# A change to a kernel

A Trainium2 kernel in raw Bass. Each change is traced through the code before it is run; then its result is given, and at the end why.

## The inputs

From the reference program:

~~~python
D_MODEL = 1024
BATCH = 1
SEQ = 256
DEPTH = 1
HEAD_DIM = 64
SWA_HEADS = 8
SWA_KV_HEADS = 2
SWA_WINDOW = 128
SWA_BLOCK = 128
RNN_WIDTH = D_MODEL
RNN_BLOCKS = 16
RNN_BLOCK_WIDTH = RNN_WIDTH // RNN_BLOCKS
RNN_CONV = 4
RGLRU_C = 8.0
MOBA_HEADS = 8
MOBA_BLOCK = 256
MOBA_TOPK = 3
NUM_BUCKETS = 32
MAX_DISTANCE = 2048
D_FF = 2816
FFN_CONV = 3
RMS_EPS = 1e-6
NEG_INF = -1e30
N_BRANCH = 3
SWA_Q = SWA_HEADS * HEAD_DIM
SWA_KV = SWA_KV_HEADS * HEAD_DIM
MOBA_W = MOBA_HEADS * HEAD_DIM
IN_WIDTHS = (SWA_Q, SWA_KV, SWA_KV, RNN_WIDTH, RNN_WIDTH, MOBA_W, MOBA_W, MOBA_W, N_BRANCH * D_MODEL)
IN_OFFSETS = tuple(sum(IN_WIDTHS[:i + 1]) for i in range(len(IN_WIDTHS) - 1))
D_IN = sum(IN_WIDTHS)
D_MIX = SWA_Q + RNN_WIDTH + MOBA_W
DEPTH_2 = 2
MEM_LEN = 256
CONV_D = D_MODEL
CONV_K = 31
N_HEADS = 8
V_DIM = 2 * HEAD_DIM
QK_D = N_HEADS * 2 * HEAD_DIM
ATTN_D = N_HEADS * V_DIM
Q_BLOCK = 128
N_BUCKETS = 32
MAX_DISTANCE_2 = 128
POOL_WINDOWS = (2, 4, 8, 16)
X_HEADS = 4
def setup_inputs(seed=0):
    out = dict(first_inputs(seed))
    for name, value in second_inputs(seed + 1).items():
        if name != "x":
            out[name + "_2"] = value
    return out
def setup_inputs(seed=0):
    import zlib
    import numpy as np
    out = dict(_drawn_inputs(seed))
    spreads = {}
    factors = {'norm_mix': 5.022,
     'norm_ffn': 2.702,
     'qnorm_a': 8.0,
     'knorm_a': 8.0,
     'sinks': 8.0,
     'rnn_conv_b': 7.56,
     'rnn_gate_a_b': 8.0,
     'rnn_gate_x_b': 8.0,
     'qnorm_c': 8.0,
     'knorm_c': 8.0,
     'ffn_conv_b': 6.599,
     'conv_dw_b_2': 2.894,
     'conv_ln_b_2': 6.385,
     'attn_lam_2': 5.036}
    for name, (base, spread) in spreads.items():
        noise = np.random.default_rng([zlib.crc32(name.encode()), seed]).standard_normal(out[name].shape)
        drawn = base * np.exp(spread * noise) if base else spread * noise
        out[name] = __import__('jax').numpy.asarray(drawn.astype(out[name].dtype))
    for name, factor in factors.items():
        out[name] = (out[name] * factor).astype(out[name].dtype)
    return out
~~~

## The kernel

This version passes the check below. Parts that the changes do not touch are left out, as marked.

~~~python
import math
from contextlib import ExitStack
import concourse.bass as bass
from concourse import mybir
F32 = mybir.dt.float32
F32R = mybir.dt.float32r
ALU = mybir.AluOpType
ACT = mybir.ActivationFunctionType
AX_X = mybir.AxisListType.X
P = 128
T = 256
TT = T // P
D = 1024
NF = D // P
# ... lines 15 to 20 stand in the diff
CONV_K = 31
RNN_K = 4
FFN_K = 3
LAYERS = 2
UNIT_KT = 4
COLS = 256
RAW = 6
# ... lines 28 to 32 left out
W_IN_1 = dict(qa=(0, 512), ka=(512, 128), va=(640, 128), xr=(768, 1024), yr=(1792, 1024), qc=(2816, 512),
# ... lines 34 to 36 left out
ROW_TILES = []
# ... lines 38 to 40 left out
        at = 0
# ... lines 42 to 60 left out
def plan(stop=None):
    S = []
# ... lines 63 to 69 left out
    def add(kind, **k):
        S.append((kind, k))
    def gemm(w, col, kts, x, evac, ft0=0, form="F", cols=COLS, side=(), src=None, **k):
# ... lines 73 to 76 left out
        for j in range(n):
            nk = min(per, kts - j * per)
# ... lines 79 to 92 left out
        for kind, k in S:
# ... lines 94 to 96 left out
        for kind, k in S:
# ... lines 98 to 100 left out
        for kind, k in S:
# ... lines 102 to 109 left out
    def split(buf, gen, src, fts=NF, ft0=0, **k):
# ... lines 111 to 158 left out
        if cfg in ("swa", "moba"):
# ... lines 160 to 181 left out
        pending.append(dict(key=key, form=form, v=xv[0], **k))
# ... lines 183 to 201 left out
    for n in range(3, NF):
        first, second, sums = mod_vector(n, initial, 2 * n)
        first_mods += [first, on_pe.pop(0), second] + behind
        behind = [sums]
    first_mods += on_pe + behind + [("mod_sum", dict(first=0, count=2 * NF, s=initial))]
    S += first_mods[:8]
    add("params", part=0)
# ... lines 209 to 214 stand in the diff
    x_stats("b1x")
    add("adapt", key="b1h", rstd="b1x", shift=0, scale=1, norm="norm_mix", after=None, v=0)
    def z1(name, j, evac, form="F", cols=COLS, **k):
        gemm("w_in", W_IN_1[name][0] + j * COLS, NF, ("H", "b1h"), evac, form=form, cols=cols, **k)
    waiting, normed = [], []
    def qk_units(name, n, dst, gain):
        for j in range(n):
            s = new_stat()
            normed.append(s)
            b = len(normed) % 2
            k = dict(dst=dst, ft=2 * j, b=b, before=normed[-3] if len(normed) > 2 else None)
# ... lines 226 to 231 left out
            waiting.append(dict(dst=dst, ft=2 * j, gain=gain, s=s, b=b))
# ... lines 233 to 280 left out
    def mod_slots(chunks):
        slots, behind = [], []
        for n in chunks:
            s = new_stat()
            first, second, sums = mod_vector(n, s, 0)
            slots += [[first], [second] + behind]
            behind = [sums, ("mod_sum", dict(first=2 * n, count=2, s=s))]
        return slots + [behind]
    add("hankel", which=0, l=0, after=None)
    xy, swa_in, moba_in = collect(inputs_xy), collect(inputs_swa), collect(inputs_moba)
    moba_in = spread(moba_in, attention("swa", 4))
    moba_in.append(("hankel", dict(which=1, l=0, after=("scores", "swa", 3))))
    xr_units = 1 + max(i for i, (kind, _) in enumerate(xy) if kind == "evac_xr")
    S += xy[:xr_units]
    def oa_part():
        split("G", "oa", "qa", fts=4)
        merge_ab()
    oa = collect(oa_part)
    moba = attention("moba", 4)
    first = len(moba) * 3 // 7
    rest = xy[xr_units:] + swa_in + moba_in + spread(oa, moba[:first])
    rest = spread(rest, rnn_slots())
    rest += spread(collect(merge_b), moba[first:])
# ... lines 304 to 307 left out
    begin = [i for i, (kind, _) in enumerate(rest) if kind == "unit"][20]
# ... lines 309 to 355 left out
    def mixer(l):
# ... lines 357 to 371 left out
        def queries_pool():
            after = readers.get("G")
# ... lines 374 to 432 left out
    def cross(l):
# ... lines 434 to 443 left out
        heads = attention(f"cross{l}", 4)
# ... lines 445 to 475 left out
def build(nc, a, out, scratch, marks, final, stop=None):
    steps, splits, raws, stat_before = plan(stop)
    ctx = ExitStack()
    sb = lambda name, shape, dt=F32: ctx.enter_context(nc.sbuf_tensor(name, shape, dt))
    RAWB = sb("raw_weights", [P, RAW, UNIT_KT, COLS])
    WH, WL = sb("weights_hi", [P, SPLIT, UNIT_KT, COLS], F32R), sb("weights_lo", [P, SPLIT, UNIT_KT, COLS], F32R)
    X, Y = sb("x_res", [P, NF, T]), sb("y", [P, NF, T])
    SQ = sb("squares", [P, NF, T])
    RX, RY, RQ = sb("rstd_x", [P, T]), sb("rstd_y", [P, T]), sb("rstd_q", [P, 2, T])
    RT = sb("rstd_tok", [P, TT])
    ASQ = sb("small_squares", [P, 2, 2, T])
    CT = sb("param_cols", [P, NCOLS])
    HALFB = sb("half_gate_bias", [P, 2 * NF])
# ... lines 489 to 495 stand in the diff
    HH, HL = sb("h_hi", [P, NF, T], F32R), sb("h_lo", [P, NF, T], F32R)
    def overlay(**shapes):
        with ExitStack() as c:
            return {n: c.enter_context(nc.sbuf_tensor(n, *(s if isinstance(s, tuple) else (s,)), F32)
                                       if not isinstance(s, tuple) else nc.sbuf_tensor(n, s[0], s[1]))
                    for n, s in shapes.items()}
    R = F32R
    o_set = overlay(rows=[P, len(ROW_TILES), P], xtok=[P, TT, D], onehot=[33, 3, LINE], relb=[33, 24],
                    lines=[8, 3, LINE], lamb=[P, LAYERS * 4 * HD], lamp=[P, LAYERS * 2, HD], lams=[P, LAYERS * 2],
# ... lines 505 to 522 left out
    RT8 = sb("adapt_gain", [P, NF])
    MGS = {"b1": SQ[:], "m": o_m["pu"][:]}
    last_x = max([k["v"] for kind, k in steps if kind == "residual"], default=0)
    n_pairs = 1 + max([k["id"] for kind, k in steps if kind.startswith("evac")], default=-1)
    last_pairs = [p for p in (n_pairs - 2, n_pairs - 1) if p >= 0]
    GP = ctx.enter_context(nc.psum_tensor("gemm_ps", [P, 2, 2, 512], F32))
    PB = ctx.enter_context(nc.psum_tensor("misc_ps", [P, 4, 512], F32))
    GPF = GP[:].rearrange("p a b c -> p (a b c)")
    PBF = PB[:].rearrange("p a b -> p (a b)")
    STAT = PB[:, 3, :]
# ... lines 533 to 539 stand in the diff
        "pe_setup", "pool_setup"]
    sems = {n: ctx.enter_context(nc.semaphore(n)) for n in names}
    count = {}
    def up(name, reached=None, by=1):
        count[name] = count.get(name, 0) + by
        if reached is not None:
            marks[reached] = (name, count[name])
        return count[name]
    def mark(reached, name):
        marks[reached] = (name, count[name])
    def at(*reached):
        assert reached in marks or not final, reached
        return marks.get(reached, (None, 1))[1]
# ... lines 553 to 563 left out
    BUF = {"x": X, "y": Y, "qa": o_b1["qa"], "ka": o_b1["ka"], "qc": o_b1["qc"], "kc": o_b1["kc"], "va": o_b1["va"],
# ... lines 565 to 578 left out
    def att(cfg, i):
        if cfg in ("swa", "moba"):
# ... lines 581 to 583 left out
            return dict(maps=2, q=[q[64 * m:64 * m + 64, i, :] for m in (0, 1)],
                        k=[k[64 * m:64 * m + 64, kt, :] for m in (0, 1)],
                        v=[[v[:, b, vcol(m):vcol(m) + HD] for b in (0, 1)] for m in (0, 1)],
                        hank=o_b1["hank1"], head=[2 * i, 2 * i + 1], E=o_b1["e1"][:, i % 2], PT=o_b1["pt1"], o=q[:, i, :],
                        causal=True, pack="pair", hname=("hank", 0 if cfg == "swa" else 1, 0))
        l = int(cfg[-1])
        if cfg[:4] == "diff":
            q, k, v = o_m["q"], o_m["k"], o_m["v"]
            return dict(maps=2, q=[q[64 * m:64 * m + 64, i, :] for m in (0, 1)],
                        k=[k[64 * m:64 * m + 64, i, :] for m in (0, 1)],
                        v=[[v[:, b, i * P:(i + 1) * P] for b in (0, 1)]], hank=o_m["hank2"], head=[i, i],
                        E=o_m["e2"], PT=o_m["pt2"], o=q[:, i, :], causal=True, pack="diff", hname=("hank", 2, l))
        q, k, v = o_c["xq"], o_c["xk"], o_c["xv"]
        return dict(maps=1, q=[[q[:, 2 * i + f, :] for f in (0, 1)]], k=[[k[:, 2 * i + f, :] for f in (0, 1)]],
                    v=[[v[:, b, (2 * i + f) * P:(2 * i + f + 1) * P] for b in (0, 1)] for f in (0, 1)],
                    hank=None, E=o_c["e3"], PT=o_c["pt3"], o=q[:, 2 * i:2 * i + 2, :], causal=False, pack="cross",
                    hname=None)
    def scores_at(c, qt, m, nk):
        return PB[:, qt, 0:nk] if c["maps"] == 1 else PB[:, m, P * qt:P * qt + nk]
# ... lines 603 to 606 left out
    def ready_of(k):
        src, f, gen = k["src"], k["f"], k["gen"]
# ... lines 609 to 627 left out
    def _(sp):
        c_cols = bass.AP(tensor=a["c"].tensor, offset=a["c"].offset, ap=[[1, P], [P, NF]])
        sp.dma_start(o_set["c_cols"][:], c_cols, allow_slow_non_contiguous=True).then_inc(sems["c_in"], 16)
        up("c_in", ("c_in",), by=16)
        src = {"norm_mix": a["norm_mix"], "norm_ffn": a["norm_ffn"], "b_mod": a["b_mod"],
# ... lines 633 to 640 left out
        def load_rows(tiles, sem, mark):
            for i in tiles:
                for name, at_, n in ROW_TILES[i][1]:
                    if name == "qk_gain":
                        for j, g in enumerate(("qnorm_a", "knorm_a", "qnorm_c", "knorm_c")):
                            for h in range(2):
                                sp.dma_start(o_set["rows"][at_ + j:at_ + j + 1, i, h * HD:(h + 1) * HD], a[g]).then_inc(sems["rows_in2"], 16)
                                up("rows_in2", by=16)
                        continue
                    ap = src[name]
                    first = used.get(name, 0)
                    used[name] = first + n
                    flat = bass.AP(tensor=ap.tensor, offset=ap.offset + first * P, ap=[[P, n], [1, P]])
                    sp.dma_start(o_set["rows"][at_:at_ + n, i, :], flat).then_inc(sems[sem], 16)
                    up(sem, mark, by=16)
        for u in raws:
            r = u["raw"]
            if r == RAW:
                sp.dma_start(IDENT[:], a["ident"]).then_inc(sems["ident_in"], 16)
                up("ident_in", ("ident",), by=16)
# ... lines 661 to 668 stand in the diff
                load_rows(range(1, len(ROW_TILES)), "rows_in2", ("rows2",))
            if r >= RAW:
                sp.wait_ge(*done(("free", r - RAW)))
            w = W_DRAM[u["w"]](u).rearrange("(k p) n -> p k n", p=P)
            if u["src"] == "mod":
                sp.dma_start(mod_raw(r), w[:, :, u["col"]:u["col"] + P]).then_inc(sems[f"raw_landed{r % RAW}"], 16)
                up(f"raw_landed{r % RAW}", ("landed", r), by=16)
                continue
            w = w[:, u["kt0"]:u["kt0"] + u["nkt"], :]
            dst = RAWB[:, r % RAW, 0:u["nkt"], :] if u["src"] == "dup" else unit_of(RAWB, r % RAW, u)
            sem = f"raw_landed{r % RAW}"
            if u["src"] == "dup":
                for g in range(4):
                    c = u["col"] + (g // 2) * HD
                    sp.dma_start(dst[:, :, g * HD:(g + 1) * HD], w[:, :, c:c + HD]).then_inc(sems[sem], 16)
                    up(sem, ("landed", r), by=16)
            else:
                sp.dma_start(dst, w[:, :, u["col"]:u["col"] + u["cols"]]).then_inc(sems[sem], 16)
                up(sem, ("landed", r), by=16)
        sp.wait_ge(sems["act_setup"], at("otok"))
        sp.dma_start(out[0].rearrange("(t p) d -> p t d", p=P), o_o["otok"][:]).then_inc(sems["y_out"], 16)
        sp.wait_ge(sems["y_out"], up("y_out", by=16))
    @block.tensor
    def _(pe):
        state = dict(att=None, scores=None)
# ... lines 694 to 696 left out
        def pe_unit(u):
# ... lines 698 to 705 left out
            ps = GP[:, u["pair"] % 2, :, :]
# ... lines 707 to 723 left out
        def pe_window(k):
            ps, u, g = STAT.rearrange("p (a t) -> p a t", a=2), BUF["pt"], k["g"]
            stat_free(k["s"])
            pe.wait_ge(*done(("tm", "pt", k["l"], g * COLS)))
            pe.wait_ge(sems["windows_in"], at("win", k["l"]))
# ... lines 729 to 734 left out
        def pe_params(k):
            if k["part"] == 0:
                pe.wait_ge(sems["ident_in"], at("ident"))
                pe.wait_ge(sems["rows_in"], at("rows"))
# ... lines 739 to 746 left out
        def pe_turn_x(k):
            pe.wait_ge(sems["x_in"], at("xtok"))
# ... lines 749 to 775 left out
        def pe_bias(k):
            pe.wait_ge(sems["bias_in"], at("bias_in"))
# ... lines 778 to 784 left out
        def pe_stat(k):
            squares = o_c["msq"] if k["key"].endswith("cm") else SQ
            stat_free(k["s"])
            pe.wait_ge(sems["vec_setup"], at("ones"))
# ... lines 789 to 801 left out
        def pe_rstd_cols(k):
            stat_free(k["s"])
            src = o_c["rm"] if k["key"].endswith("cm") else RX
            pe.wait_ge(sems["act_norm"], at("rstd", k["key"]))
            for t in range(TT):
                mm = pe.transpose(STAT[:, t * P:(t + 1) * P], src[:, t * P:(t + 1) * P], IDENT[:])
            mm.then_inc(sems["pe_norm"], 1)
            up("pe_norm", ("rt_ps", k["s"]))
        def pe_qk_norm(k):
            stat_free(k["s"])
            pe.wait_ge(sems["act_drain"], at("asq", k["dst"], k["ft"]))
            pe.wait_ge(sems["consts_in"], at("consts"))
            mm = pe.matmul(STAT[:, :], HEADS[:], ASQ[:, k["b"]].rearrange("p a t -> p (a t)"), start=True, stop=True)
            mm.then_inc(sems["pe_norm"], 1)
            up("pe_norm", ("stat", k["s"]))
# ... lines 817 to 828 stand in the diff
            elif k["cfg"][:4] == "diff":
                pe.wait_ge(sems["vec_drain"], at("fm", "q", int(k["cfg"][-1]), k["i"] // 2 * 2))
            else:
                pe.wait_ge(sems["vec_drain"], at("fm", "xq", int(k["cfg"][-1]), 2 * k["i"]))
                pe.wait_ge(sems["vec_drain"], at("fm", "xk", int(k["cfg"][-1]), 6))
            for qt in range(2):
                nk = P * (qt + 1) if c["causal"] else T
                for m in range(c["maps"]):
                    ps = scores_at(c, qt, m, nk)
                    if c["pack"] == "cross":
                        for f in (0, 1):
# ... lines 840 to 847 stand in the diff
            c, m = att(k["cfg"], k["i"]), k["m"]
            pe.wait_ge(sems["vec_attn"], at("probs", k["cfg"], k["i"]))
            if m:
                pe.wait_ge(sems["act_attn"], at("pt", k["cfg"], k["i"], 0))
            elif state["att"] is not None:
                pe.wait_ge(sems["vec_attn"], at("o_raw", *state["att"]))
                if state["att"][0][:4] == "diff":
                    pe.wait_ge(sems["act_attn"], at("o_sq", *state["att"]))
            for kb in (0, 1):
                for qt in ((0, 1) if kb == 0 or c["pack"] == "cross" else (1,)):
                    at_ = qt * P if kb == 0 else 2 * P + (qt * P if c["pack"] == "cross" else 0)
                    mm = pe.transpose(TURN[:, at_:at_ + P], c["E"][:, qt, m, kb * P:(kb + 1) * P], IDENT[:])
            mm.then_inc(sems["pe_attn"], 1)
            up("pe_attn", ("turned", k["cfg"], k["i"], m))
        def pe_pv(k):
            c = att(k["cfg"], k["i"])
            pe.wait_ge(sems["act_attn"], at("pt", k["cfg"], k["i"], 1 if c["pack"] == "pair" else 0))
            if c["pack"] == "cross":
                pe.wait_ge(*done(("tm", "xv", int(k["cfg"][-1]), k["i"] * COLS)))
            elif k["cfg"][:4] != "diff":
                pe.wait_ge(*done(("tm", {"swa": "va", "moba": "vc"}[k["cfg"]], 0)))
            PT = c["PT"]
# ... lines 870 to 879 left out
            mm.then_inc(sems["pe_attn"], 1)
            up("pe_attn", ("o_ps", k["cfg"], k["i"]))
            state["att"] = (k["cfg"], k["i"])
        def pe_subln(k):
            stat_free(k["s"])
            pe.wait_ge(sems["act_attn"], at("o_sq", k["cfg"], k["i"]))
            mm = pe.matmul(STAT[:, :], ONES[:], ASQ[:, k["i"] // 2 % 2].rearrange("p a t -> p (a t)"), start=True,
                           stop=True)
            mm.then_inc(sems["pe_attn"], 1)
            up("pe_attn", ("stat", k["s"]))
        def pe_rnn_gate(k):
            stat_free(k["s"])
            pe.wait_ge(sems["vec_rnn"], at("xc", k["f"]))
            pe.wait_ge(sems["blocks_in"], at("blocks"))
            pe.wait_ge(sems["pool_setup"], at("bd_zero"))
# ... lines 895 to 913 left out
        def pe_mem_turn(k):
            pe.wait_ge(sems["mem_in"], at("memt", k["l"]))
            if state["att"] is not None:
                pe.wait_ge(sems["vec_attn"], at("o_raw", *state["att"]))
                if state["att"][0][:4] == "diff":
                    pe.wait_ge(sems["act_attn"], at("o_sq", *state["att"]))
# ... lines 920 to 938 left out
        parts = dict(unit=pe_unit, window=pe_window, params=pe_params, turn_x=pe_turn_x, mod=pe_mod, mod_col=pe_mod_col, bias=pe_bias, stat=pe_stat, ystat=pe_ystat,
# ... lines 940 to 942 left out
        for kind, k in steps:
# ... lines 944 to 946 left out
    def _(act):
        state = dict(rq=None)
# ... lines 949 to 987 left out
                act.copy(o_set["lines"][:, i, :], PB[0:8, i, 0:LINE]).then_inc(sems["act_setup"], 1)
# ... lines 989 to 1003 left out
        def act_adapt(k):
            for f in range(NF):
                act.wait_ge(sems["vec_norm"], at("adapted", k["key"], f))
                if k["after"] is not None:
                    act.wait_ge(sems["gemm_done"], at("unit", k["after"]))
                act.activation(HH[:, f, :], Y[:, f, :], ACT.Identity, bias=MODC[:, 8 * k["shift"] + f:8 * k["shift"] + f + 1]).then_inc(sems["act_split"], 1)
                up("act_split", ("split_hi", "H", k["key"], f))
        def act_split(k):
# ... lines 1012 to 1014 left out
            if k["after"] is not None:
                act.wait_ge(sems["gemm_done"], at("unit", k["after"]))
            src = source(k)
            c = k.get("col")
            scale = 0.5 if k.get("half") else 1.0
            act.activation(h[:, k["ft0"] + f, :], src, ACT.Copy, scale=col(c[0], c[1] + f) if c else scale).then_inc(sems["act_split"], 1)
# ... lines 1021 to 1036 left out
        def act_evac_qk(k):
# ... lines 1038 to 1043 left out
            mark(("asq", k["dst"], k["ft"]), "act_drain")
        def act_qk_norm(k):
            act.wait_ge(sems["pe_norm"], at("stat", k["s"]))
            if state["rq"] is not None:
                act.wait_ge(*done(state["rq"]))
            rstd(RQ[:].rearrange("p a t -> p (a t)"), STAT[:, :], 1.0 / HD, 0, "act_norm", ("rstd_q", k["s"]), k["s"])
            state["rq"] = ("rq_read", k["s"])
        def act_evac_v1(k):
            act.wait_ge(sems["gemm_done"], at("unit", k["last_unit"]))
            act.copy(BUF[k["dst"]][:, :, k["c0"]:k["c0"] + k["cols"]], GP[:, k["id"] % 2, :, 0:k["cols"]]).then_inc(sems["act_drain"], 1)
            up("act_drain", ("evac", k["id"]))
            mark(("tm", k["dst"], 0), "act_drain")
        def act_softmax(k):
            c = att(k["cfg"], k["i"])
            act.wait_ge(sems["vec_attn"], at("max", k["cfg"], k["i"]))
            for qt in range(2):
# ... lines 1060 to 1066 stand in the diff
                up("act_attn", ("sink_exp", k["cfg"], k["i"]))
        def act_turn(k):
            c, m = att(k["cfg"], k["i"]), k["m"]
            act.wait_ge(sems["pe_attn"], at("turned", k["cfg"], k["i"], m))
            n = 512 if c["pack"] == "cross" else 384
            act.copy(c["PT"][:, m * n:(m + 1) * n], TURN[:, 0:n]).then_inc(sems["act_attn"], 1)
            up("act_attn", ("pt", k["cfg"], k["i"], m))
        def act_pv(k):
            if k["cfg"][:4] == "diff":
                act.wait_ge(sems["pe_attn"], at("o_ps", k["cfg"], k["i"]))
                act.activation(ASQ[:, k["i"] // 2 % 2, k["i"] % 2, :], PV[:, 0:T], ACT.Square).then_inc(sems["act_attn"], 1)
                up("act_attn", ("o_sq", k["cfg"], k["i"]))
        def act_subln(k):
            act.wait_ge(sems["pe_attn"], at("stat", k["s"]))
            if state["rq"] is not None:
                act.wait_ge(*done(state["rq"]))
            rstd(RQ[:].rearrange("p a t -> p (a t)"), STAT[:, :], 1.0 / (2 * HD), 0, "act_attn", ("rstd_q", k["s"]), k["s"])
            state["rq"] = ("rq_read", k["s"])
        def act_evac_xr(k):
            act.wait_ge(sems["gemm_done"], at("unit", k["last_unit"]))
            act.wait_ge(sems["vec_rnn"], at("pads1"))
# ... lines 1088 to 1102 left out
        def act_rnn_gate(k):
# ... lines 1104 to 1108 left out
            for g in range(2):
                act.activation(o_b1["rg"][:, f % 2, g, :], STAT[:, g * T:(g + 1) * T], ACT.Tanh, scale=0.5,
                               bias=HALFB[:, 8 * g + f:8 * g + f + 1]).then_inc(sems["act_rnn"], 1)
                up("act_rnn", ("stat_read", k["s"]))
            mark(("gate_tanh", "rnn", f), "act_rnn")
        def act_rnn_in(k):
# ... lines 1115 to 1117 left out
            act.activation(o_b1["xr"][:, f, 0:T], s, ACT.Exp, scale=-1.0).then_inc(sems["act_rnn"], 1)
# ... lines 1119 to 1149 left out
        def act_up1(k):
# ... lines 1151 to 1157 left out
            act.copy(o_f1["up"][:, v, :, FFN_K - 1:], slot(k["id"])).then_inc(sems["act_drain"], 1)
# ... lines 1159 to 1161 left out
            for i in range(2):
                f = 22 * v + 2 * j + i
                act.activation(o_f1["uc"][:, j % 2, v, i, :], slot(k["id"])[:, i, :], ACT.Identity,
                               scale=col("ffn_conv_w", 44 * (FFN_K - 1) + f),
                               bias=col("ffn_conv_b", f)).then_inc(sems["act_drain"], 1)
                up("act_drain", ("evac", k["id"]))
        def act_hid_split(k):
            h = xbuf("HID", k["gen"])[0]
            src = o_f1["hf1"] if k["gen"] == "b1u" else o_f2["hf"]
# ... lines 1171 to 1215 left out
        parts = dict(setup=act_setup, params=act_params, bias=act_bias, log_exp=act_log_exp, square=act_square, rstd=act_rstd, adapt=act_adapt,
# ... lines 1217 to 1220 left out
                     hid_split=act_hid_split, conv31=act_conv31, cln_mean=act_cln_mean, cln_var=act_cln_var,
                     cln_out=act_cln_out, window=act_window, evac_pool_w=act_evac_pool_w, finish=act_finish)
        for kind, k in steps:
# ... lines 1224 to 1230 left out
    def _(dve):
# ... lines 1232 to 1255 left out
            dve.wait_ge(sems["small_in"], at("small"))
# ... lines 1257 to 1314 left out
            if u["by"] == "tensor":
# ... lines 1316 to 1343 left out
            dve.wait_ge(sems["line_out"], at("lines_out"))
# ... lines 1345 to 1352 left out
        def vec_split(k):
            h, l_ = xbuf(k["buf"], k["gen"])
            f, d = k["f"], k["ft0"] + k["f"]
            src = source(k)
# ... lines 1357 to 1393 left out
        def vec_evac_qk(k):
            dve.wait_ge(sems["act_drain"], at("asq", k["dst"], k["ft"]))
            dve.tensor_copy(BUF[k["dst"]][:, k["ft"]:k["ft"] + 2, :], slot(k["id"])).then_inc(sems["vec_drain"], 1)
            up("vec_drain", ("evac", k["id"]))
            mark(("qk_raw", k["dst"], k["ft"]), "vec_drain")
        def vec_qk_norm(k):
            d = BUF[k["dst"]][:, k["ft"]:k["ft"] + 2, :]
            dve.wait_ge(sems["act_norm"], at("rstd_q", k["s"]))
            dve.wait_ge(sems["vec_drain"], at("qk_raw", k["dst"], k["ft"]))
# ... lines 1403 to 1405 left out
        def vec_scaled(k):
            dve.wait_ge(sems["gemm_done"], at("unit", k["last_unit"]))
            dve.wait_ge(sems["act_norm"], at("rstd", k["x"][1]))
            dve.scalar_tensor_tensor(out=BUF[k["dst"]][:, k["ft"]:k["ft"] + 2, :], in0=slot(k["id"]), scalar=k["by"], in1=bc((o_c["rm"] if k["x"][0] == "M" else RX)[:]), op0=ALU.mult, op1=ALU.mult).then_inc(sems["vec_drain"], 1)
            up("vec_drain", ("evac", k["id"]))
            mark(("fm", k["dst"], k["l"], k["ft"]), "vec_drain")
        def vec_v2(k):
            dve.wait_ge(sems["gemm_done"], at("unit", k["last_unit"]))
            for t in range(TT):
                dve.tensor_scalar(BUF[k["dst"]][:, t, k["c0"]:k["c0"] + k["cols"]], GP[:, k["id"] % 2, t, 0:k["cols"]], RT[:, t:t + 1], None, ALU.mult).then_inc(sems["vec_drain"], 1)
                up("vec_drain", ("evac", k["id"]))
            mark(("tm", k["dst"], k["l"]), "vec_drain")
            for c in range(k["c0"], k["c0"] + k["cols"], COLS):
                mark(("tm", k["dst"], k["l"], c), "vec_drain")
        def vec_softmax(k):
# ... lines 1421 to 1429 stand in the diff
                i = k["i"]
                dve.wait_ge(sems["vec_attn"], at("max", k["cfg"], k["i"]))
                for qt in range(2):
                    j = slice(2 * qt, 2 * qt + 2)
                    dve.tensor_tensor(NM[:, j], NM[:, j], SINK[:, 2 * i:2 * i + 2], ALU.min).then_inc(sems["vec_attn"], 1)
                    last_min = up("vec_attn")
                dve.wait_ge(sems["vec_attn"], last_min)
                for qt in range(2):
                    j = slice(2 * qt, 2 * qt + 2)
                    dve.tensor_tensor(ES[:, j], NM[:, j], SINK[:, 2 * i:2 * i + 2], ALU.subtract).then_inc(sems["vec_attn"], 1)
                    up("vec_attn", ("max", k["cfg"], k["i"]))
                dve.wait_ge(sems["act_attn"], at("sink_exp", k["cfg"], k["i"]))
            dve.wait_ge(sems["act_attn"], at("exps", k["cfg"], k["i"]))
            js = slice(0, 4) if M == 2 else slice(0, 3, 2)
            if sink:
                dve.tensor_tensor(DEN[:], DEN[:], ES[:], ALU.add).then_inc(sems["vec_attn"], 1)
                dve.wait_ge(sems["vec_attn"], up("vec_attn"))
            dve.reciprocal(RD[:, js], DEN[:, js]).then_inc(sems["vec_attn"], 1)
            dve.wait_ge(sems["vec_attn"], up("vec_attn"))
            E = c["E"]
            if c["pack"] == "diff":
                l = int(k["cfg"][-1])
                dve.tensor_scalar(RD[:, 1:4:2], RD[:, 1:4:2], LAM[:, l:l + 1], None, ALU.mult).then_inc(sems["vec_attn"], 1)
                dve.wait_ge(sems["vec_attn"], up("vec_attn"))
                second = []
                for qt in range(2):
                    nk = P * (qt + 1)
                    dve.tensor_scalar(E[:, qt, 1, 0:nk], E[:, qt, 1, 0:nk], RD[:, 2 * qt + 1:2 * qt + 2], None, ALU.mult).then_inc(sems["vec_attn"], 1)
                    second.append(up("vec_attn"))
                for qt in range(2):
                    nk = P * (qt + 1)
                    dve.wait_ge(sems["vec_attn"], second[qt])
                    dve.scalar_tensor_tensor(out=E[:, qt, 0, 0:nk], in0=E[:, qt, 0, 0:nk], scalar=RD[:, 2 * qt:2 * qt + 1], in1=E[:, qt, 1, 0:nk], op0=ALU.mult, op1=ALU.add).then_inc(sems["vec_attn"], 1)
                    up("vec_attn", ("probs", k["cfg"], k["i"]))
            else:
                for qt in range(2):
                    nk = P * (qt + 1) if c["causal"] else T
                    for m in range(M):
                        j = 2 * qt + m
                        dve.tensor_scalar(E[:, qt, m, 0:nk], E[:, qt, m, 0:nk], RD[:, j:j + 1], None, ALU.mult).then_inc(sems["vec_attn"], 1)
                        up("vec_attn", ("probs", k["cfg"], k["i"]))
        def vec_pv(k):
            c = att(k["cfg"], k["i"])
            dve.wait_ge(sems["pe_attn"], at("o_ps", k["cfg"], k["i"]))
            if c["pack"] == "diff":
                dve.wait_ge(sems["act_attn"], at("o_sq", k["cfg"], k["i"]))
            src = PV[:, 0:T] if c["pack"] != "cross" else PV.rearrange("p (f t) -> p f t", f=2)
            dve.tensor_copy(c["o"], src).then_inc(sems["vec_attn"], 1)
# ... lines 1478 to 1480 left out
        def vec_subln(k):
            o = o_m["q"][:, k["i"] - 1:k["i"] + 1, :]
            dve.wait_ge(sems["act_attn"], at("rstd_q", k["s"]))
            dve.wait_ge(sems["vec_attn"], at("o_raw", k["cfg"], k["i"]))
            dve.scalar_tensor_tensor(out=o, in0=o, scalar=col("subln" + k["cfg"][-1]), in1=RQ[:], op0=ALU.mult,
                                     op1=ALU.mult).then_inc(sems["vec_attn"], 1)
# ... lines 1487 to 1489 left out
        def vec_pads1(k):
            dve.wait_ge(sems["vec_norm"], at("split", "H", "b1h", 7))
            dve.memset(o_b1["xr"][:, :, 0:RNN_K - 1], 0.0).then_inc(sems["vec_rnn"], 1)
            dve.wait_ge(sems["vec_rnn"], up("vec_rnn", ("pads1",)))
        def vec_pads_f1(k):
            dve.memset(o_f1["up"][:, :, :, 0:FFN_K - 1], 0.0).then_inc(sems["vec_ffn"], 1)
# ... lines 1496 to 1685 left out
        parts = dict(setup=vec_setup, params=vec_params, turn_x=vec_turn_x, mod=vec_mod, mod_sum=vec_mod_sum, adapt=vec_adapt, split=vec_split,
                     scaled_y=vec_scaled_y, residual=vec_residual, rstd_cols=vec_rstd_cols, evac_qk=vec_evac_qk, qk_norm=vec_qk_norm,
                     evac_scaled=vec_scaled, evac_v2=vec_v2, softmax=vec_softmax, pv=vec_pv, subln=vec_subln,
                     pads1=vec_pads1, pads_f1=vec_pads_f1, rnn_conv=vec_rnn_conv, rnn_in=vec_rnn_in, rnn_mult=vec_rnn_mult, evac_yr=vec_evac_yr, gelu=vec_gelu, conv31=vec_conv31, rnn_scan=vec_rnn_scan,
# ... lines 1690 to 1693 left out
        for kind, k in steps:
# ... lines 1695 to 1698 left out
            if kind in parts:
                parts[kind](k)
    @block.gpsimd
    def _(pool):
        def pool_setup(k):
            pool.dma_start(o_set["sinks_in"][:], bass.AP(tensor=a["sinks"].tensor, offset=0, ap=[[0, P], [1, 8]])).then_inc(sems["small_in"], 16)
            up("small_in", by=16)
            pool.dma_start(o_set["lamb"][:], bass.AP(tensor=a["attn_lam_2"].tensor, offset=0, ap=[[0, P], [1, LAYERS * 4 * HD]])).then_inc(sems["small_in"], 16)
            up("small_in", ("small",), by=16)
            pool.dma_start(o_set["onehot"][:], a["onehot"]).then_inc(sems["bias_in"], 16)
            up("bias_in", by=16)
            pool.dma_start(o_set["relb"][0:32, 0:16], a["rel_bias"]).then_inc(sems["bias_in"], 16)
            up("bias_in", by=16)
            pool.dma_start(o_set["relb"][0:32, 16:24], a["rel_bias_2"]).then_inc(sems["bias_in"], 16)
# ... lines 1713 to 1727 stand in the diff
                pool.dma_start(o_m["win"][:], a["windows"]).then_inc(sems["windows_in"], 16)
                up("windows_in", ("win", k["l"]), by=16)
        def pool_blocks(k):
            pool.wait_ge(sems["line_out"], at("lines_out"))
            pool.wait_ge(sems["vec_setup"], at("setup_end"))
            pool.memset(o_b1["bd"][:], 0.0).then_inc(sems["pool_setup"], 1)
            pool.wait_ge(sems["pool_setup"], up("pool_setup", ("bd_zero",)))
            for g, n in enumerate(("rnn_gate_a_w", "rnn_gate_x_w")):
                w = a[n][0].rearrange("(f two) k n -> two k f n", two=2)
                for h in range(2):
                    pool.dma_start(o_b1["bd"][h * HD:(h + 1) * HD, :, g, h * HD:(h + 1) * HD], w[h]).then_inc(sems["blocks_in"], 16)
                    up("blocks_in", ("blocks",), by=16)
        def pool_hid_split(k):
            h, l_ = xbuf("HID", k["gen"])
            src = (o_f1["hf1"] if k["gen"] == "b1u" else o_f2["hf"])[:, k["j"] % 2]
            s = slice(2 * k["j"], 2 * k["j"] + 2)
            pool.wait_ge(sems["act_ffn"], at("hid_hi", k["gen"], k["j"]))
            pool.tensor_tensor(l_[:, s, :], src, h[:, s, :], ALU.subtract).then_inc(sems["hidden_rest"], 1)
            up("hidden_rest", ("split", "HID", k["gen"], 2 * k["j"]))
            mark(("split", "HID", k["gen"], 2 * k["j"] + 1), "hidden_rest")
        def pool_mem_load(k):
# ... lines 1749 to 1755 stand in the diff
    ctx.close()
OUT_SHAPE = (1, T, D)
def shape_constants():
    import numpy as np
    def one_hot(max_distance, masked):
        d = 255 - np.arange(LINE)
        dist = np.maximum(d, 0)
        ratio = np.log(np.maximum(dist, 1).astype(np.float32) / np.float32(16)) / np.float32(math.log(max_distance / 16))
        large = np.minimum(16 + (ratio * np.float32(16)).astype(np.int32), 31)
        bucket = np.where(dist < 16, dist, large)
        o = np.zeros((33, LINE), np.float32)
        o[bucket, np.arange(LINE)] = 1.0
        o[32] = np.where(masked(d), NEG, 0.0)
        return o
    onehot = np.stack([one_hot(2048, lambda d: (d < 0) | (d >= 128)), one_hot(2048, lambda d: d < 0),
                       one_hot(128, lambda d: d < 0)], axis=1)
    heads = np.zeros((P, P), np.float32)
    heads[:HD, :HD] = heads[HD:, HD:] = 1.0
    t = np.arange(T)
    windows = []
    for w in (2, 4, 8, 16):
        behind = t[None, :] - t[:, None]
        share = (1.0 / np.minimum(t + 1, w)).astype(np.float32)
# ... lines 1779 to 1791 stand in the diff
    from concourse.bass_utils import run_bass_kernel_spmd
    arrays = {n: np.ascontiguousarray(v) for n, v in inputs.items()} | shape_constants()
    marks = {}
    for final in (False, True):
        nc = bacc.Bacc("TRN2", target_bir_lowering=False, num_devices=1)
        build(nc, *declare(nc, arrays), marks, final)
    r = run_bass_kernel_spmd(nc, [{f"in_{n}_dram": v for n, v in arrays.items()}], core_ids=[0])
    return r.results[0]["out_0_dram"]
~~~

## The check

Each version is built for the chip and then run in the instruction-level simulator with its race detector on. The run must end, and the outputs must be finite and agree with the reference within bounds. A version can fail by a data race, a semaphore race, a deadlock, NaN or inf, wrong values, a read of memory that it has not written, or a refusal by the build. The simulator fills memory that was never written with NaN and refuses most reads of bytes that still belong to an earlier tile.

## Change 1, to the kernel above

~~~diff
--- before.py
+++ after.py
@@ -15,6 +15,7 @@
 DFF = 2816
 HD = 64
 LINE = 384
+ROWS = P * (LINE + 1)
 RMS_EPS = 1e-6
 LN_EPS = 1e-5
 RGLRU_C = 8.0
@@ -209,6 +210,8 @@
     add("turn_x")
     S += first_mods[8:16]
     add("bias")
+    for i in range(3):
+        add("bias_rows", which=i)
     S += first_mods[16:]
     for m in range(AHEAD):
         add("presplit", m=m)
@@ -489,7 +492,7 @@
     MODC = sb("mod_cols", [P, 48])
     ACC = sb("mod_partial", [P, 2, COLS])
     CC, SP4, QG = sb("silu_c", [P, NF]), sb("softplus4", [P, NF]), sb("qk_gains", [P, 4])
-    ONES, IDENT, FLIP, HEADS = (sb(n, [P, P]) for n in ("ones", "ident", "flip", "headsum"))
+    ONES, IDENT, HEADS = (sb(n, [P, P]) for n in ("ones", "ident", "headsum"))
     EPS = sb("eps", [P, 4])
     LAM, SINK = sb("neg_lam", [P, LAYERS]), sb("neg_sinks", [P, 8])
     NM, DEN, RD, ES = sb("neg_max", [P, 4]), sb("den", [P, 4]), sb("rden", [P, 4]), sb("sink_exp", [P, 4])
@@ -533,7 +536,7 @@
     TURN = PB[:, 2, :]
     PV = PB[:, 2, :]
     names = [f"raw_landed{i}" for i in range(RAW)] + [
-        "consts_in", "ident_in", "x_in", "bias_in", "small_in", "windows_in", "hankel_in", "line_out", "mem_in", "rows_in", "blocks_in", "y_out",
+        "consts_in", "ident_in", "x_in", "bias_in", "small_in", "windows_in", "hankel_in", "line_out", "bias_rows", "mem_in", "rows_in", "blocks_in", "y_out",
         "weights_rounded", "weights_rest", "gemm_done", "act_drain", "vec_drain", "act_norm", "vec_norm", "pe_norm",
         "act_attn", "vec_attn", "pe_attn", "act_rnn", "vec_rnn", "pe_rnn", "act_ffn", "vec_ffn", "act_split",
         "vec_split", "act_conv", "vec_conv", "hidden_rest", "vec_mod", "c_in", "rows_in2", "act_gelu", "vec_gelu", "pe_mod", "act_setup", "vec_setup",
@@ -661,8 +664,6 @@
                 load_rows((0,), "rows_in", ("rows",))
                 sp.dma_start(o_set["xtok"][:], a["x"][0].rearrange("(t p) d -> p t d", p=P)).then_inc(sems["x_in"], 16)
                 up("x_in", ("xtok",), by=16)
-                sp.dma_start(FLIP[:], a["flip"]).then_inc(sems["consts_in"], 16)
-                up("consts_in", by=16)
                 sp.dma_start(HEADS[:], a["headsum"]).then_inc(sems["consts_in"], 16)
                 up("consts_in", ("consts",), by=16)
             if r == 2 * NF + 3:
@@ -817,12 +818,13 @@
         def pe_scores(k):
             c = att(k["cfg"], k["i"])
             if state["scores"] is not None:
-                pe.wait_ge(sems["act_attn"], at("exps", *state["scores"]))
+                if state["scores"][0][:5] == "cross":
+                    pe.wait_ge(sems["act_attn"], at("exps", *state["scores"]))
+                else:
+                    pe.wait_ge(sems["vec_attn"], at("biased", *state["scores"]))
             else:
                 pe.wait_ge(sems["act_setup"], at("lines_read"))
             state["scores"] = (k["cfg"], k["i"])
-            if c["hname"] is not None:
-                pe.wait_ge(sems["hankel_in"], at(*c["hname"]))
             if k["cfg"] in ("swa", "moba"):
                 pe.wait_ge(sems["vec_norm"], at("qk", "qa" if k["cfg"] == "swa" else "qc", k["i"] // 2 * 2))
                 pe.wait_ge(sems["vec_norm"], at("qk", "ka", 0))
@@ -840,8 +842,7 @@
                             mm = pe.matmul(ps, c["q"][0][f][:, qt * P:(qt + 1) * P], c["k"][0][f], start=f == 0,
                                            stop=f == 1)
                     else:
-                        pe.matmul(ps, c["q"][m][:, qt * P:(qt + 1) * P], c["k"][m][:, 0:nk], start=True, stop=False)
-                        mm = pe.matmul(ps, FLIP[:], c["hank"][:, c["head"][m], T - nk:T], start=False, stop=True)
+                        mm = pe.matmul(ps, c["q"][m][:, qt * P:(qt + 1) * P], c["k"][m][:, 0:nk], start=True, stop=True)
             mm.then_inc(sems["pe_attn"], 1)
             up("pe_attn", ("scores", k["cfg"], k["i"]))
         def pe_turn(k):
@@ -1060,7 +1061,8 @@
                 nk = P * (qt + 1) if c["causal"] else T
                 for m in range(c["maps"]):
                     j = 2 * qt + m
-                    act.activation(c["E"][:, qt, m, 0:nk], scores_at(c, qt, m, nk), ACT.Exp, bias=NM[:, j:j + 1], accum_out=DEN[:, j:j + 1]).then_inc(sems["act_attn"], 1)
+                    logits = scores_at(c, qt, m, nk) if c["maps"] == 1 else c["E"][:, qt, m, 0:nk]
+                    act.activation(c["E"][:, qt, m, 0:nk], logits, ACT.Exp, bias=NM[:, j:j + 1], accum_out=DEN[:, j:j + 1]).then_inc(sems["act_attn"], 1)
                     up("act_attn", ("exps", k["cfg"], k["i"]))
             if k["cfg"] == "swa":
                 act.activation(ES[:], ES[:], ACT.Exp).then_inc(sems["act_attn"], 1)
@@ -1421,9 +1423,28 @@
             V, c = "vec_attn", att(k["cfg"], k["i"])
             M = c["maps"]
             dve.wait_ge(sems["pe_attn"], at("scores", k["cfg"], k["i"]))
+            if M == 2:
+                dve.wait_ge(sems["hankel_in"], at(*c["hname"]))
+                if c["pack"] == "diff":
+                    if k["i"]:
+                        dve.wait_ge(sems["pe_attn"], at("turned", k["cfg"], k["i"] - 1, 0))
+                elif k["i"] >= 2:
+                    dve.wait_ge(sems["pe_attn"], at("turned", k["cfg"], k["i"] - 2, 1))
+                elif k["cfg"] == "moba":
+                    dve.wait_ge(sems["pe_attn"], at("turned", "swa", k["i"] + 2, 1))
+                biased = []
+                for qt in range(2):
+                    nk = P * (qt + 1)
+                    rows = c["hank"][:, c["head"][0]:c["head"][0] + (1 if c["pack"] == "diff" else 2), T - nk:T]
+                    if c["pack"] == "diff":
+                        rows = rows.to_broadcast([P, 2, nk])
+                    dve.tensor_tensor(c["E"][:, qt, :, 0:nk], PB[:, 0:2, P * qt:P * qt + nk], rows, ALU.add).then_inc(sems["vec_attn"], 1)
+                    biased.append(up("vec_attn", ("biased", k["cfg"], k["i"])))
             for qt in range(2):
                 nk = P * (qt + 1) if c["causal"] else T
-                dve.tensor_reduce(NM[:, 2 * qt:2 * qt + M], PB[:, 0:2, P * qt:P * qt + nk] if M == 2 else PB[:, qt, 0:nk], AX_X, ALU.max, negate=True).then_inc(sems["vec_attn"], 1)
+                if M == 2:
+                    dve.wait_ge(sems["vec_attn"], biased[qt])
+                dve.tensor_reduce(NM[:, 2 * qt:2 * qt + M], c["E"][:, qt, :, 0:nk] if M == 2 else PB[:, qt, 0:nk], AX_X, ALU.max, negate=True).then_inc(sems["vec_attn"], 1)
                 up("vec_attn", ("max", k["cfg"], k["i"]))
             sink = k["cfg"] == "swa"
             if sink:
@@ -1713,15 +1734,23 @@
             up("bias_in", ("bias_in",), by=16)
         def pool_bias(k):
             pool.wait_ge(sems["act_setup"], at("lines_read"))
-            pool.dma_start(scratch.rearrange("i h j -> h i j"), o_set["lines"][:]).then_inc(sems["line_out"], 16)
+            lines = bass.AP(tensor=scratch.tensor, offset=0, ap=[[LINE, 8], [8 * LINE, 3], [1, LINE]])
+            pool.dma_start(lines, o_set["lines"][:]).then_inc(sems["line_out"], 16)
             up("line_out", ("lines_out",), by=16)
+        def pool_bias_rows(k):
+            i = k["which"]
+            pool.wait_ge(sems["line_out"], at("lines_out"))
+            src = bass.AP(tensor=scratch.tensor, offset=i * 8 * LINE, ap=[[LINE, 8], [0, P], [1, LINE]])
+            dst = bass.AP(tensor=scratch.tensor, offset=3 * 8 * LINE + i * 8 * ROWS, ap=[[ROWS, 8], [LINE + 1, P], [1, LINE]])
+            pool.dma_start(dst, src).then_inc(sems["bias_rows"], 16)
+            up("bias_rows", ("bias_rows",), by=16)
         def pool_hankel(k):
-            pool.wait_ge(sems["line_out"], at("lines_out"))
+            pool.wait_ge(sems["bias_rows"], at("bias_rows"))
             pool.wait_ge(sems["vec_setup"], at("setup_end"))
             if k["after"] is not None:
                 pool.wait_ge(*done(k["after"]))
             dst = o_m["hank2"] if k["which"] == 2 else o_b1["hank1"]
-            src = bass.AP(tensor=scratch.tensor, offset=k["which"] * 8 * LINE, ap=[[1, P], [LINE, 8], [1, T]])
+            src = bass.AP(tensor=scratch.tensor, offset=3 * 8 * LINE + k["which"] * 8 * ROWS + P - 1, ap=[[LINE, P], [ROWS, 8], [1, T]])
             pool.dma_start(dst[:], src).then_inc(sems["hankel_in"], 16)
             up("hankel_in", ("hank", k["which"], k["l"]), by=16)
             if k["which"] == 2:
@@ -1749,7 +1778,7 @@
             pool.wait_ge(sems["vec_split"], at(*k["after"]))
             pool.dma_start(o_c["memt"][:], a["mem_2"][0].rearrange("(t p) d -> p t d", p=P)).then_inc(sems["mem_in"], 16)
             up("mem_in", ("memt", k["l"]), by=16)
-        parts = dict(setup=pool_setup, bias=pool_bias, hankel=pool_hankel, mem_load=pool_mem_load, hid_split=pool_hid_split, pads1=pool_blocks)
+        parts = dict(setup=pool_setup, bias=pool_bias, bias_rows=pool_bias_rows, hankel=pool_hankel, mem_load=pool_mem_load, hid_split=pool_hid_split, pads1=pool_blocks)
         for kind, k in steps:
             if kind in parts:
                 parts[kind](k)
@@ -1779,13 +1808,12 @@
         m = np.where((behind >= 0) & (behind < w), share[None, :], np.float32(0.0)) - np.eye(T, dtype=np.float32)
         windows.append(np.concatenate([m[:P], m[P:, P:]], axis=1))
     windows = np.ascontiguousarray(np.stack(windows, axis=1).astype(np.float32))
-    return {"ident": np.eye(P, dtype=np.float32), "flip": np.ascontiguousarray(np.eye(P, dtype=np.float32)[::-1]),
-            "headsum": heads, "onehot": np.ascontiguousarray(onehot), "windows": windows}
+    return {"ident": np.eye(P, dtype=np.float32), "headsum": heads, "onehot": np.ascontiguousarray(onehot), "windows": windows}
 def declare(nc, arrays):
     aps = {n: nc.dram_tensor(f"in_{n}_dram", v.shape, mybir.dt.from_np(v.dtype), kind="ExternalInput").ap()
            for n, v in arrays.items()}
     out = nc.dram_tensor("out_0_dram", OUT_SHAPE, F32, kind="ExternalOutput").ap()
-    return aps, out, nc.dram_tensor("bias_lines", (3, 8, LINE), F32, kind="Internal").ap()
+    return aps, out, nc.dram_tensor("bias_lines", (3 * 8 * (LINE + ROWS),), F32, kind="Internal").ap()
 def kernel(**inputs):
     import numpy as np
     import concourse.bacc as bacc
~~~

### Trace

1. The hunks in order:
 - `ROWS = P * (LINE + 1)` = 128·385 = 49280, a new constant.
 - Plan: three `bias_rows` steps after `bias`.
 - `FLIP` dropped from SBUF; its DMA and one `consts_in` increment dropped.
 - New semaphore `bias_rows`.
 - `pe_scores`: the wait on the previous scores becomes `biased` (`vec_attn`) except after cross; the `hankel_in` wait and the FLIP matmul go, so each PSUM group is one matmul.
 - `act_softmax`: for two maps, Exp reads `c["E"]` instead of PSUM.
 - `vec_softmax`: waits on `hankel_in` and `turned`, then adds PB banks 0 and 1 to `c["hank"]` into `E`; the max reads `E`.
 - Pool: the lines store is flat, `pool_bias_rows` copies DRAM to DRAM, `pool_hankel` reads skewed rows.
 - Constants and scratch: `flip` leaves, scratch is flat with 3·8·(LINE+ROWS) elements.

2. Scratch addressing. Does the skew give the value that FLIP gave? Row p of a head is written at `LINE + 1` = 385 per row: address 385p + j holds line[j], j in 0..383. The read is at `P - 1` + 384p + t = 385p + (127 − p + t), so hank[p, h, t] = line[127−p+t]. The old load had hank[p] = line[p+t], and FLIP reversed the partitions, giving the same value. The index runs from 0 (p=127, t=0) to 382 (p=0, t=255). The unwritten gap at j = 384 is never touched. For qt=0 the slice T−nk = 128 gives line[255−(p−key)], the distance p−key. For qt=1, T−nk = 0 gives line[255−(p+128−key)]. Correct.

3. Scratch bounds. The top block begins at 3·8·384 = 9216, and heads occupy 24·49280 elements; the allocation is 24·(384+49280), the same sum. Destination rows are 384 long with step 385, so no element is named twice; the source step of 0 is a repeated read, which the Trainium skill's DMA page permits. Each copy has 8·128 = 1024 runs, as many as the old hankel load with its 128·8 runs.

4. Pool ordering of the setup. `pool_bias_rows` waits on `lines_out` = 16 before reading the lines. Its three copies bring `bias_rows` to 48, and `pool_hankel` waits with `at("bias_rows")`, whose last mark is 48, the full count of all three. The dropped direct `line_out` wait is implied, since the same Pool stream waited on it before each copy. This closes on the 48.

5. Removed constants. With FLIP gone, `consts_in` counts only HEADS, 16, and `("consts",)` is marked there; `pe_qk_norm` waits on that mark. No printed line still names FLIP or `a["flip"]`. SBUF shrinks by 512 bytes a partition.

6. Operands of the new add. `PB[:, 0:2, P*qt:P*qt+nk]` is [128, 2, nk] from PSUM, and `rows` is SBUF, so only one PSUM tensor input is used, which is the limit. For swa and moba, `head` = [2i, 2i+1], so the slice takes two adjacent heads; for diff it is one head broadcast to 2. Shapes agree with `E[:, qt, :, 0:nk]`. Map m lies in bank m at column P·qt, as `scores_at` says. qt=0 covers columns 0..127 and qt=1 covers 128..383, so no overlap.

7. DVE and ACT around E. Does the max read E before the add lands? `dve.wait_ge(sems["vec_attn"], biased[qt])` stands before each reduce. ACT waits on `max`, which follows both adds; Exp then reads and writes E in place at identical addresses. Closed for both.

8. Reuse of E. For i ≥ 2, e1 slot i%2 was last read by the transposes of i−2; the wait is `turned` (i−2, 1). Moba 0 and 1 wait on swa 2 and 3, the same slots. Diff waits on `turned` (i−1, 0); its only turn is m=0, because `PT` holds the combined map. What orders the first diff head against older bytes of the overlay sits in left-out lines.

9. PSUM reuse by scores. After `biased`, nothing reads PB 0/1 for two-map heads, because max and Exp use E; so `biased` suffices for the next PE write. After cross, `exps` is still awaited. Closed. Whether the waits form a cycle depends on `attention`, which is left out; a single diff E needs the turn of i−1 before head i in any case.

10. Who reads `hank1` now, and who overwrites it? Formerly PE read it inside `pe_scores`, so the `scores` mark meant that the read was over. Now DVE reads it in `tensor_tensor(..., rows, ALU.add)`, which runs after `dve.wait_ge(sems["pe_attn"], at("scores", ...))`. The reload for moba is in the plan: `("hankel", dict(which=1, l=0, after=("scores", "swa", 3)))`. That line is in no hunk.

11. Running it for swa head 3. PE raises `pe_attn` for ("scores","swa",3). Two engines are released by that same increment:
 - Pool: `pool.wait_ge(*done(k["after"]))` passes, then `pool.dma_start(dst[:], src)` writes all 8 heads of `o_b1["hank1"]`.
 - DVE: reads `hank1[:, 6:8, 128:256]`, then `hank1[:, 6:8, 0:256]`.
 Both touch heads 6 and 7.

12. Does another wait order them? Pool's other waits in `pool_hankel` are `bias_rows` = 48 and `setup_end`, both early. The Pool steps before it are setup, bias, bias_rows, the first hankel and `pool_blocks`; their printed waits are setup-time ones. None waits on ("biased","swa",3) or any later mark. In the other direction, DVE at swa 3 waits for ("hank",0,0), the first load, not the second. So no edge runs either way.

13. Are earlier heads safe? PE's scores for swa 3 wait on ("biased","swa",2), so heads 0 to 5 are read before the reload. That chain also includes ("hank",0,0), so the first load has landed and the two loads do not share `hankel_in` in flight. Only swa head 3 is exposed. For `hank2` in later layers the `after` argument is in left-out lines.

14. Weighing. Addressing, counts, E reuse and operand legality close. The fault is the moba reload of `hank1`, still guarded by the PE scores mark while DVE has become the reader: a DMA write and a DVE read of the same SBUF bytes with no order, on every schedule for a happens-before detector. Wrong bias values could follow in practice, but the race is met first. The forecast is a data race on `hank1` at swa head 3.

Verdict before the run: it fails with a data race (chance of passing: 4 in 100).

### Result

The version failed with a data race.

~~~text
RaceCondition: Single-core race (core 0)
READ(hank1) without proper synchronization with prior op WRITE(hank1) that updates hankel_in to 32, but this READ only waited on hankel_in >= 16. The prior op is SDMA packets on SWDGE queue 0 (qPoolDynamic) engines 0,1,2,3,4,5,6,7,8,9,10,11,12,13,14,15 (#14 on engine 0).
Prior Instruction I-32905 :  PL DMACopy wait:S[pe_attn]>=10 out=[dt.float32@hank1_set:[[2048, 128], [256, 8], [1, 256]]] in=[dt.float32@bias_lines_set+403583:[[384, 128], [49280, 8], [1, 256]]] queue=qPoolDynamic mode=Copy oob_is_err=True cce_op=AluOpType.bypass single_packet=False ant_dge_precooked=False  update:S[hankel_in]+=16
Current Instruction I-27670 : DVE TensorTensor wait:S[pe_attn]>=8 out=[dt.float32@e1_set+1024:[[2048, 128], [256, 2], [1, 128]]] in=[dt.float32@misc_ps_set:[[2048, 128], [512, 2], [1, 128]], dt.float32@hank1_set+1664:[[2048, 128], [256, 2], [1, 128]]] op=AluOpType.add  update:S[vec_attn]++1
~~~

## Trying a fix

Steps 10 to 12 found it. Pool's `pe_attn` >= 10 is scores swa 3, after which the second load lifts `hankel_in` to 32. DVE's `hank1` offset 1664 = 6·256 + 128 is head 6 at qt=0; its `pe_attn` >= 8 is likely turned swa 1. The reload must wait for ("biased", "swa", 3).

~~~diff
--- before.py
+++ after.py
@@ -293,5 +293,5 @@
     xy, swa_in, moba_in = collect(inputs_xy), collect(inputs_swa), collect(inputs_moba)
     moba_in = spread(moba_in, attention("swa", 4))
-    moba_in.append(("hankel", dict(which=1, l=0, after=("scores", "swa", 3))))
+    moba_in.append(("hankel", dict(which=1, l=0, after=("biased", "swa", 3))))
     xr_units = 1 + max(i for i, (kind, _) in enumerate(xy) if kind == "evac_xr")
     S += xy[:xr_units]
~~~

The `biased` mark ends at the second add of swa head 3, so Pool's reload follows every swa read of `hank1`, and the first load's wait precedes it. No increment changes. DVE reaches those adds without the reload, so no cycle appears. The remaining risk lies in left-out lines: the `after` of the `hank2` loads, and overlay bytes under `e2` that DVE now writes first instead of ACT. The odds still favour a pass. Chance of passing: 77 in 100.

The patched version passed the check.

The run confirms that the race on `hank1` is gone and that no second fault shows in the simulator; the patched version was not run on a chip. The patch cures the fault: the mark ends at the qt = 1 add, the last swa read of `hank1`. The reload can no longer overlap swa head 3's adds, which is the order that was missing. The `e2` risk was a guess at left-out lines, and `done`, which turns the new mark into Pool's wait, is left out too.

## Why change 1 failed

A read and a write of the same bytes on different engines or DMA queues need an order between them, by a wait or a chain of waits; the message reports that this read and this write had none. Before change 1, PE read `hank1` in the FLIP matmul, ahead of the increment marked `scores`, so that mark protected the reload. A chip could be harmed too: the Trainium skill's overview page calls unsynchronised concurrent access a real hazard, and this reload replaces the bias being read.

The trace in hindsight. Steps 10 to 12 decided it and hold. Step 1's "each PSUM group is one matmul" applies to the two-map heads, since a cross group still has two matmuls. Steps 8, 9 and 13 left the first diff head's E, a possible wait cycle and `hank2` to left-out lines; the patched version, otherwise unchanged, passes with all three as they are, which settles them in the simulator only. Step 14 named no second fault, and the run showed none.

To carry over. When a change moves the read of a reloaded buffer from one engine to another, look up every step that overwrites the buffer, and check that its waits, directly or through a chain, order it after the new read, even where that line is outside the diff.
